# A change to a kernel

A Trainium2 kernel in Tile. Each change is traced through the code before it is run; then its result is given, and at the end why.

## The inputs

From the reference program:

~~~python
D_MODEL = 1024
BATCH = 1
SEQ = 1024
DEPTH = 1
CTX_LEN = 256
GRID_W = 64
EPS = 1e-6
N_MOD = 6
MLA_HEADS = 8
Q_LORA = 256
KV_LORA = 128
QK_NOPE = 128
QK_ROPE = 64
V_DIM = 128
ROPE_THETA = 10000.0
ATTN_SCALE = (QK_NOPE + QK_ROPE) ** -0.5
Q_BLOCK = 128
D_INNER = 2 * D_MODEL
SSD_HEADDIM = 64
SSD_HEADS = D_INNER // SSD_HEADDIM
SSD_GROUPS = 4
HEADS_PER_GROUP = SSD_HEADS // SSD_GROUPS
D_STATE = 128
CONV_W = 5
CONV_DIM = D_INNER + 2 * SSD_GROUPS * D_STATE
CHUNK = 128
D_FF = -(-8 * D_MODEL // (3 * 256)) * 256
IN_SIZES = (Q_LORA, KV_LORA, QK_ROPE, D_INNER, CONV_DIM, 2 * SSD_HEADS, 2 * D_MODEL)
D_IN_PROJ = sum(IN_SIZES)
kernel_name = "hybrid_mla_ssd_dit_layer"
_first_inputs = setup_inputs
_narrow_inputs = setup_inputs
~~~

The reference program's inputs, by name, type and shape:

~~~text
x: float32 [1, 1024, 1024]
c: float32 [1, 1024]
ctx: float32 [1, 256, 1024]
c_ctx: float32 [1024]
w_ada: float32 [1, 1024, 6144]
b_ada: float32 [1, 6144]
w_norm_mix: float32 [1, 1024]
w_in: float32 [1, 1024, 7680]
w_q_norm: float32 [1, 256]
w_uq: float32 [1, 256, 1536]
w_kv_norm: float32 [1, 128]
w_ukv: float32 [1, 128, 2048]
conv_w: float32 [1, 5, 3072]
conv_b: float32 [1, 3072]
dt_bias: float32 [1, 2, 32]
a_log: float32 [1, 2, 32]
d_skip: float32 [1, 32]
w_ssd_norm: float32 [1, 2048]
w_o_mla: float32 [1, 1024, 1024]
w_o_ssd: float32 [1, 2048, 1024]
w_out: float32 [1, 1024, 1024]
w_norm_ffn: float32 [1, 1024]
w_ffn_in: float32 [1, 1024, 5632]
w_ffn_down: float32 [1, 2816, 1024]
w_norm_final: float32 [1024]
~~~

## The kernel

This version passes the check below. Parts that the changes do not touch are left out, as marked.

~~~python
import math
from contextlib import ExitStack
import numpy as np
import concourse.bass as bass
import concourse.tile as tile
from concourse import mybir
from concourse._compat import with_exitstack
F32 = mybir.dt.float32
F32R = mybir.dt.float32r
BF16 = mybir.dt.bfloat16
AF = mybir.ActivationFunctionType
ALU = mybir.AluOpType
AX = mybir.AxisListType
PSUM = bass.MemoryType.PSUM
DRAM = bass.MemoryType.DRAM
P = 128
D = 1024
T = 1024
TCX = 256
NT = T // P
NC = NT + TCX // P
TA = T + TCX
KD = D // P
EPS = 1e-6
GRID_W = 64
H = 8
ROPE = 64
ATTN_SCALE = (128 + 64) ** -0.5
DIN = 2048
G = 4
R = 8
HD = 64
NST = 128
FF = 2816
NFF = FF // P
THETA = 10000.0
C_WMIX, C_WFFN, C_WFIN, C_WQN, C_WKVN = 0, 8, 16, 24, 26
C_CONVW, C_CONVB, C_WSSD, C_BADA, C_C, C_DSK = 27, 147, 171, 187, 235, 251
C_N = 267
K_ID, K_ONE, K_SEL2, K_UP, K_LO, K_CK, K_SK, K_CS = 0, 128, 256, 258, 386, 514, 770, 1026
K_N = 1026 + 2048
R_X, R_B = 0, 512
RA_N = 640
R_BT, R_CT, R_XD, R_SZ = 0, 128, 256, 768
RB_N = 1280
NU, NW, NE = 80, 20, 4
ZG_A, ZG_B, ZG_C, ZG_D, ZG_E = 0, 2, 5, 6, 0
@with_exitstack
def hybrid_layer(ctx, tc, ins, out):
    nc = tc.nc
    V, S, GP, PE, SY = nc.vector, nc.scalar, nc.gpsimd, nc.tensor, nc.sync
    def pool(name, bufs=1, space=None, side=None, es=ctx):
        kw = {"reuse_waits": "tile"}
        if space is not None:
            kw["space"] = space
        if space == DRAM:
            kw = {"space": DRAM}
        if side is not None:
            kw["side"] = side
        return es.enter_context(tc.tile_pool(name=name, bufs=bufs, **kw))
    cp = pool("const")
    esW = ExitStack()
    wp = pool("w", side="right", es=esW)
    dr = pool("dram", space=DRAM)
    xT_d = dr.tile([KD, P, T], F32, name="xT_d")
    mq_d = [dr.tile([4, P, TA], F32, name=f"mq_d{s}") for s in "hl"]
    csT_d = dr.tile([NT, 64, P], F32, name="csT_d")
    ra_d = [dr.tile([NC, P, RA_N], F32, name=f"ra_d{g}") for g in range(G)]
    rb_d = [dr.tile([NT, P, RB_N], F32, name=f"rb_d{g}") for g in range(G)]
    sb_d = [[dr.tile([P, 512], F32, name=f"sb_d{g}_{c}") for c in range(NT)] for g in range(G)]
    sf_d = [dr.tile([P, 512], F32, name=f"sf_d{g}") for g in range(G)]
    gT_d = [dr.tile([P, T], F32, name=f"gT_d{k}") for k in range(16)]
    oT_d = [dr.tile([P, T], F32, name=f"oT_d{k}") for k in range(H)]
    x1_d = [dr.tile([P, T], F32, name=f"x1_d{k}") for k in range(KD)]
    bt_d = [[dr.tile([P, 512], F32, name=f"bt_d{i}_{j}") for j in range(NFF // 2)] for i in range(7)]
    y2_d = [dr.tile([4, P, T], F32, name=f"y2_d{k}") for k in range(G)]
    kc = cp.tile([P, K_UP], F32, name="kc")
    cols = cp.tile([P, C_N], F32, name="cols")
# ... lines 79 to 83 left out
    epsc = cp.tile([P, 1], F32, name="epsc")
    V.memset(epsc, EPS)
    modt = cp.tile([P, 6, KD, 2], F32, name="modt")
    a1 = cp.tile([P, KD, 2], F32, name="a1")
    a2 = cp.tile([P, KD], F32, name="a2")
    def wload(src, scale=None):
        n = src.shape[-1]
        raw = wp.tile([P, n], F32, tag="wr", name="wraw", bufs=2)
        hi = wp.tile([P, n], F32R, tag="wh", name="whi", bufs=4)
        lo = wp.tile([P, n], F32R, tag="wl", name="wlo", bufs=4)
        SY.dma_start(raw, src)
        if scale is not None:
            r3 = raw.rearrange("p (k c) -> p k c", c=P)
            GP.tensor_tensor(r3, r3, bc3(scale, P), ALU.mult)
        S.activation(hi, raw, AF.Copy)
        V.tensor_tensor(lo, raw, hi, ALU.subtract)
        return hi, lo
# ... lines 101 to 111 left out
    wpos = [0]
    def wnext(ahead=2):
        i = wpos[0]
        wpos[0] += 1
        while len(wtiles) < min(i + 1 + ahead, len(wseq)):
            n, j, sc = wseq[len(wtiles)]
            wtiles.append(wload(ins[n][j], sc))
        return wtiles[i]
    def mm3(ps, sh, sl, mh, ml, first, last, more=False):
        PE.matmul(ps, lhsT=sh, rhs=mh, start=first, stop=False, skip_group_check=more)
        PE.matmul(ps, lhsT=sh, rhs=ml, start=False, stop=False, skip_group_check=more)
        PE.matmul(ps, lhsT=sl, rhs=mh, start=False, stop=last, skip_group_check=more)
    def bc3(ap, n):
        return ap.unsqueeze(2).to_broadcast([ap.shape[0], ap.shape[1], n])
    def hs(hf):
        return slice(hf * 512, hf * 512 + 512)
    def ada_cols(j, hf, pa, pc):
        S.activation(rows, pa, AF.Copy)
        for q in range(4):
            PE.matmul(pc[:, 2 * q : 2 * q + 2], lhsT=rows[:, q * P : q * P + P], rhs=sel2, start=True, stop=True)
        o = C_BADA + 8 * j + 4 * hf
        V.tensor_tensor(modt[:, j, 4 * hf : 4 * hf + 4], pc[:, 0:8].rearrange("p (b v) -> p b v", v=2),
                        bc3(cols[:, o : o + 4], 2), ALU.add)
    def ada_steps(j, wtile, pa, pc):
        for k in range(KD):
            w = wtile(ins["w_ada"][j * KD + k])
            i = k % 4
            for hf in range(2):
                PE.matmul(pa[hf][32 * i : 32 * i + 32, :], lhsT=lc[:, k, :], rhs=w[:, hs(hf)],
                          start=k < 4, stop=k >= 4, tile_position=(0, 32 * i))
            if k < KD - 1:
                yield
        for hf in range(2):
            ada_cols(j, hf, pa[hf], pc)
        yield
    def steps(it, n):
        for _ in range(n):
            if next(it, 0) == 0:
                return
    esH = ExitStack()
    hp = pool("hT", side="right", es=esH)
    hT = [[hp.tile([P, T], F32R, name=f"hT{s}{k}") for k in range(KD)] for s in "hl"]
    esHc = ExitStack()
    hcp = pool("hcT", side="right", es=esHc)
    hcT = [[hcp.tile([P, TCX], F32R, name=f"hcT{s}{k}") for k in range(KD)] for s in "hl"]
    esD = ExitStack()
    dp = pool("dtp", es=esD)
    dt_t = dp.tile([P, NC, 64], F32, name="dt_t")
    cs_t = dp.tile([P, NC, 64], F32, name="cs_t")
    wst_t = dp.tile([P, NC, 64], F32, name="wst_t")
    dec_t = dp.tile([P, NC, 64], F32, name="dec_t")
    lc = dp.tile([P, KD, 32], F32, name="lc")
    rows = dp.tile([P, 512], F32, name="rows")
    msk = dp.tile([P, 2 * P], F32, name="msk")
# ... lines 166 to 171 left out
    cs_ = ap_.tile([P, 16], F32, name="cs_")
# ... lines 173 to 177 left out
    def wada(src):
        na[0] += 1
        w = wp.tile([P, 1024], F32, tag=("wh", "wl")[na[0] % 2], name="wada", bufs=4)
        SY.dma_start(w, src)
        return w
    def ada_in(j, ps, wtile):
        return ada_steps(j, wtile, [ps.tile([P, 512], F32, tag="pa", name="pa", bufs=2) for _ in range(2)],
                         ps.tile([P, 512], F32, tag="pc", name="pc", bufs=1))
    def xraw(t):
        xr = ap_.tile([P, D], F32, tag="xr", name="xr", bufs=6)
        SY.dma_start(xr, ins["ctx"][(t - NT) * P : (t - NT + 1) * P] if t >= NT else ins["x"][t * P : t * P + P])
        return xr
    def xkeep(xr, xs):
        for q in range(2):
            pt = psA.tile([P, 512], F32, tag="ptx", name="ptx", bufs=2)
            for b in range(4):
                k = q * 4 + b
                PE.transpose(pt[:, b * P : b * P + P], xr[:, k * P : k * P + P], ident)
            S.activation(xs[:, q * 4 : q * 4 + 4], pt.rearrange("p (b l) -> p b l", l=P), AF.Copy)
    def xstore(t, xs):
        SY.dma_start(xT_d[:, :, t * P : t * P + P].rearrange("k p l -> p k l"), xs)
    def xscale(xr):
        st = ap_.tile([P, 2], F32, tag="st", name="st", bufs=12)
        sq = ap_.tile([P, D], BF16, tag="xsq", name="xsq", bufs=1)
        S.activation(sq, xr, AF.Square, accum_out=st[:, 0:1])
        S.activation(st[:, 1:2], st[:, 0:1], AF.Sqrt, scale=1.0 / D, bias=epsc)
        V.reciprocal(st[:, 1:2], st[:, 1:2])
        V.tensor_scalar(xr, xr, st[:, 1:2], None, ALU.mult)
    def modulated(hf, xn):
        n = len(xn) * P
        v = 0 if hf < 2 else 1
        for k in range(KD):
            pt = psA.tile([P, 512], F32, tag="pt", name="pt", bufs=3)
            for i, x_ in enumerate(xn):
                PE.transpose(pt[:, i * P : i * P + P], x_[:, k * P : k * P + P], ident)
            hf32 = ap_.tile([P, 512], F32, tag="hf32", name="hf32", bufs=2)
# ... lines 214 to 228 left out
    for t in range(4):
        xs_t.append(xp.tile([P, KD, P], F32, name=f"xs{t}"))
# ... lines 231 to 241 left out
    ck = bp.tile([P, NT, 32], F32, name="ck")
    sk = bp.tile([P, NT, 32], F32, name="sk")
    dtb = bp.tile([P, 64], F32, name="dtb")
    nega = bp.tile([P, 64], F32, name="nega")
    dr_ = bp.tile([P, NC, 64], F32, name="dr_")
    w1 = bp.tile([P, NC, 64], F32, name="w1")
    def misc_tile(t):
        c0 = 0 if t < NT else 256
        n = 512 - c0
        pm = psB.tile([P, 512], F32, tag="pm", name="pm", bufs=2)
# ... lines 252 to 259 left out
        mt = bp.tile([P, 512], F32, tag="mt", name="mt", bufs=3)
        st = bp.tile([P, 2], F32, tag="stb", name="stb", bufs=3)
        junk = bp.tile([P, 256], F32, tag="junkb", name="junkb", bufs=1)
# ... lines 263 to 274 left out
        if t < NT:
            r4 = bp.tile([P, 4, 32], F32, tag="r4", name="r4", bufs=2)
# ... lines 277 to 288 left out
    def misc_out(t, mt):
        b0 = 0 if t < NT else 2
        pt = psB.tile([P, 4, P], F32, tag="pt", name="ptb", bufs=1)
        for b in range(b0, 4):
            PE.transpose(pt[:, b, :], mt[:, b * P : b * P + P], ident)
        of = bp.tile([P, 4, P], F32, tag="of", name="of", bufs=2)
        oh = bp.tile([P, 4, P], F32R, tag="oh", name="oh", bufs=2)
        ol = bp.tile([P, 4, P], F32R, tag="ol", name="ol", bufs=2)
# ... lines 297 to 319 left out
    def xprep(t):
        if t < NT:
            xs = ap_.tile([P, KD, P], F32, tag="xs", name="xs", bufs=1)
            xkeep(xn_t[t], xs)
            xstore(t, xs)
        xscale(xn_t[t])
    pend = [None]
    def misc(t):
        mt = misc_tile(t)
        if pend[0] is not None:
            misc_out(*pend[0])
        pend[0] = (t, mt)
# ... lines 332 to 350 left out
    UW = T + 4 + TCX + 4
    def proj_block(w, pps):
        wh, wl = w
        for k in range(KD):
            c = slice(k * P, k * P + P)
            for hf in range(2):
                mm3(pps[hf], wh[:, c], wl[:, c], hT[0][k][:, hs(hf)], hT[1][k][:, hs(hf)], k == 0, k == KD - 1)
    def xbc_mm(b):
        w = wnext()
        pps = [ps1.tile([P, 512], F32, tag="pp", name="pp", bufs=5) for _ in range(2)]
        proj_block(w, pps)
        if b < 20:
            ppc = ps1.tile([P, 512], F32, tag="pp", name="ppc", bufs=5)
            for k in range(KD):
                c = slice(k * P, k * P + P)
                mm3(ppc[:, 0:TCX], w[0][:, c], w[1][:, c], hcT[0][k], hcT[1][k], k == 0, k == KD - 1)
            pps.append(ppc)
        return pps
# ... lines 369 to 374 left out
    S.activation(u_, ax, AF.Exp, scale=-1.0)
# ... lines 376 to 383 left out
    pcf = psB.tile([P, NC, 32], F32, tag="pm", name="pcf", bufs=2)
    pcb = psB.tile([P, NC, 32], F32, tag="pm", name="pcb", bufs=2)
# ... lines 386 to 389 left out
    for q in range(2):
        ptt = psB.tile([P, 5, 64], F32, tag="pm", name="ptt", bufs=2)
# ... lines 392 to 397 left out
    for q in range(2):
        pct = psB.tile([64, 4, P], F32, tag="pt", name="pct", bufs=1)
        for i in range(4):
            PE.transpose(pct[:, i, :], cs_t[:, q * 4 + i, :], ident)
        cst = bp.tile([64, 4, P], F32, tag="cst", name="cst", bufs=1)
# ... lines 403 to 405 left out
    esB.close()
    def h8(t_, dirn, g, t):
        o = dirn * 32 + g * R
        return t_[:, t, o : o + R]
    def v8(ap):
        return ap.rearrange("p (h q) -> p h q", q=HD)
    def weighted(g, t, dirn, xap):
        xw = sc.tile([P, 512], F32, tag="xw", name="xw", bufs=2)
        GP.tensor_tensor(v8(xw), v8(xap), bc3(h8(wst_t, dirn, g, t), HD), ALU.mult)
        return xw
    def chunk_state(g, t, dirn, s_prev, pst):
        sn = (s1p if dirn else sc).tile([P, 512], F32, tag=f"s{dirn}", name="sn", bufs=2)
        if s_prev is None:
            V.tensor_copy(sn, pst)
        else:
            GP.tensor_tensor(v8(sn), v8(s_prev), bc3(h8(dec_t, dirn, g, t), HD), ALU.mult)
            V.tensor_tensor(sn, sn, pst, ALU.add)
        return sn
    def split_lo(tag, src, lo=None):
        hi = s1p.tile([P, src.shape[-1]], F32R, tag=tag, name=tag, bufs=2)
        if lo is None:
            lo = src.bitcast(F32R)
        S.activation(hi, src, AF.Copy)
        V.tensor_tensor(lo, src, hi, ALU.subtract)
        return hi, lo
    def reverse_scan(g, new_ps):
# ... lines 432 to 434 left out
        def fetch(i):
            t, dirn = seq[i]
            if t not in cache or i > 3:
                xb = s1p.tile([P, RA_N], F32, tag="xb", name="xb", bufs=2)
                SY.dma_start(xb, ra_d[g][t])
                cache[t] = xb[:, R_X : R_X + 512], split_lo("bh", xb[:, R_B : R_B + P])
            xap, b_ = cache[t]
            xl = s1p.tile([P, 512], F32R, tag="xl", name="xl", bufs=2)
            return b_ + split_lo("xh", weighted(g, t, dirn, xap), xl)
# ... lines 444 to 455 left out
    with ExitStack() as es:
        p1 = pool("pc1", es=es)
        ps1b = pool("psC1b", space=PSUM, es=es)
        def ps_pt():
            return ps1b.tile([P, 512], F32, tag="pt", name="ptc", bufs=3)
        def xbc_conv(b, pps):
            nn = UW - 4 if b < 20 else T
            u = p1.tile([P, UW], F32, tag="u", name="u", bufs=2)
# ... lines 464 to 470 left out
            sv = p1.tile([P, UW - 4], F32, tag="sv", name="sv", bufs=2)
            def cw(j):
                o = C_CONVW + b * 5 + j
                return cols[:, o : o + 1]
# ... lines 475 to 479 left out
        def xbc_out(b, sv):
            sv3 = sv[:, 0:T].rearrange("p (c l) -> p c l", l=P)
            def trans(f_off, g):
                xt = p1.tile([P, NC, P], F32, tag="xt", name="xt", bufs=1)
                for q in range(3):
                    tl = range(4 * q, min(4 * q + 4, NC))
                    n = len(tl)
                    pt = ps_pt()
                    for i, t in enumerate(tl):
                        o = t * P if t < NT else T + 4 + (t - NT) * P
                        PE.transpose(pt[:, i * P : i * P + P], sv[:, o : o + P], ident)
                    (V.tensor_copy if q == 1 else S.copy)(
                        xt[:, 4 * q : 4 * q + n, :], pt[:, 0 : n * P].rearrange("p (c l) -> p c l", l=P))
                SY.dma_start(ra_d[g][:, :, f_off : f_off + P].rearrange("c p f -> p c f"), xt)
            def rb_store(off, src):
                SY.dma_start(rb_d[g][:, :, off : off + P].rearrange("c p f -> p c f"), src)
            if b < 16:
                g, bb = b // 4, b % 4
                trans(R_X + bb * P, g)
                xd = p1.tile([P, NT, P], F32, tag="xd", name="xd", bufs=1)
# ... lines 500 to 509 left out
        def ada_load():
            j, hf = halves[0]
            ws = []
            for k in range(KD):
                w = p1.tile([P, 512], F32, tag="wa2", name="wa2", bufs=8)
                S.dma_start(w, ins["w_ada"][j * KD + k][:, hs(hf)])
                ws.append(w)
            return ws
        def ada_half(ws):
            j, hf = halves.pop(0)
            pa = ps1.tile([P, 512], F32, tag="pp", name="pa", bufs=5)
            for k in range(KD):
                i = k % 4
                PE.matmul(pa[32 * i : 32 * i + 32, :], lhsT=lc[:, k, :], rhs=ws[k], start=k < 4, stop=k >= 4,
                          tile_position=(0, 32 * i))
            ada_cols(j, hf, pa, ps_pt())
# ... lines 526 to 570 left out
        for i in range(4):
            steps(scan, 3)
            steps(zg_steps(lambda: ps1.tile([P, 512], F32, tag="pp", name="pp", bufs=5),
                           lambda: p1.tile([P, T], F32, tag="xd", name="zt1", bufs=1)), 100)
# ... lines 575 to 577 left out
    with ExitStack() as es:
        p2 = pool("pc2", es=es)
        ps2 = pool("psC2", space=PSUM, es=es)
        def zg_all():
            for _ in range(28):
                yield from zg_steps(lambda: ps2.tile([P, 512], F32, tag="pp", name="pp2", bufs=3),
                                    lambda: p2.tile([P, T], F32, tag="zt", name="zt", bufs=1))
        zg = zg_all()
        def ld(tag, src, shape, bufs=2):
            t_ = p2.tile(shape, F32, tag=tag, name=tag, bufs=bufs)
            SY.dma_start(t_, src)
            return t_
        def load_in(i):
            g, t = i // NT, i % NT
            return dict(
                bc=ld("bc", rb_d[g][t][:, 0:R_XD], [P, R_XD], 4),
                cf=ld("cf", csT_d[t, g * R : g * R + R, :].partition_broadcast(P), [P, R, P]),
                cb=ld("cb", csT_d[t, 32 + g * R : 32 + g * R + R, :].partition_broadcast(P), [P, R, P]))
        def load_out(i, c):
            g, t = i // NT, i % NT
            c["sb"] = ld("sbt", sb_d[g][t], [P, 512])
            c["ra"] = ld("ra", ra_d[g][t], [P, RA_N])
            c["xz"] = ld("xz", rb_d[g][t][:, R_XD:RB_N], [P, RB_N - R_XD])
        def in_a(i, c):
# ... lines 602 to 604 left out
            c["xm"] = [p2.tile([P, 4, P], F32, tag="xm", name="xm", bufs=6) for _ in range(2)]
# ... lines 606 to 609 left out
            pg = ps2.tile([P, P], F32, tag="pg", name="pg", bufs=1)
            PE.matmul(pg, lhsT=bT, rhs=cT, start=True, stop=True)
            gw = p2.tile([P, 2, P], F32, tag="gw", name="gw", bufs=3)
# ... lines 613 to 622 left out
            ef = p2.tile([P, 2, 2, 2, P], F32, tag="ef", name="ef", bufs=3)
# ... lines 624 to 629 left out
        def in_b(i, c):
# ... lines 631 to 633 left out
            for hh in range(2):
                um = p2.tile([P, 4, P], F32, tag="um", name="um", bufs=3)
# ... lines 636 to 642 left out
        def out_a(i, c, sf):
# ... lines 644 to 647 left out
            for hh in range(2):
                py = ps2.tile([P, 2, 2, P], F32, tag="py", name="py", bufs=2)
# ... lines 650 to 654 left out
            if t < NT - 1:
                pst = ps2.tile([P, 512], F32, tag="pst", name="pst", bufs=1)
# ... lines 657 to 662 left out
            pyd = ps2.tile([P, 4, P], F32, tag="pyd", name="pyd", bufs=1)
# ... lines 664 to 672 left out
        def out_b(i, c):
            yt = p2.tile([P, 2, 2, P], F32, tag="yt", name="yt", bufs=2)
            V.tensor_tensor(yt, c["ef"][:, :, 0], c["pyd"].rearrange("p (a j) l -> p a j l", j=2), ALU.add)
            GP.tensor_tensor(yt, yt, c["xz"][:, R_SZ - R_XD : RB_N - R_XD].rearrange("p (a j l) -> p a j l", j=2, l=P), ALU.mult)
            return yt.rearrange("p a j l -> p (a j) l")
        def chunk_end(i, yt):
            g, t = i // NT, i % NT
            SY.dma_start(y2_d[g][:, :, t * P : t * P + P].rearrange("j p l -> p j l"), yt)
# ... lines 681 to 690 left out
        for i in range(n):
            if i % NT == 0:
                sf = sc.tile([P, 512], F32, tag="s0", name="sf", bufs=2)
                SY.dma_start(sf, sf_d[i // NT])
            c = cs.pop(i)
            steps(zg, ZG_A)
            sf = out_a(i, c, sf)
# ... lines 698 to 708 left out
        steps(zg, 1000)
    esD.close()
    esH.close()
    with ExitStack() as es:
        pf = pool("pd0", es=es)
        p3 = pool("pd1", es=es)
        pe_ = pool("pd2", es=es)
        pv_ = pool("pd3", es=es)
        psD = pool("psD", space=PSUM, es=es)
        def load2(pl, j, n, name):
            r_ = []
            for s_ in range(2):
                t_ = pl[s_].tile([P, n], F32R, name=name + "hl"[s_])
                SY.dma_start(t_.bitcast(F32), mq_d[s_][j][:, 0:n])
                r_.append(t_)
            return r_
        ckv = load2((pf, pe_), 2, TA, "ckv")
        cq = [load2((pe_, pe_), b, T, f"cq{b}") for b in range(2)]
        cs4 = pe_.tile([P, T], F32, name="cs4")
        sn2 = pe_.tile([P, T], F32, name="sn2")
        SY.dma_start(cs4, ins["consts"][:, K_CS : K_CS + T])
        SY.dma_start(sn2, ins["consts"][:, K_CS + T : K_CS + 2 * T])
        krh, krl = load2((p3, p3), 3, TA, "kr")
        wk = wnext()
        wv = wnext(1)
        kk, qq, vv, uq, qrs = {}, {}, {}, {}, {}
        def head_q(h, hf):
# ... lines 736 to 739 left out
            qh, ql = [p3.tile([P, 512], F32R, tag=n_, name=n_, bufs=2) for n_ in ("qh", "ql")]
            pq = psD.tile([P, T], F32, tag="sA", name="pq", bufs=2)
# ... lines 742 to 748 left out
            if pair:
                pr_ = pq[:, 512:1024]
                rt = p3.tile([P, 512], F32, tag="rt", name="rt", bufs=1)
                rs = wp.tile([P, 512], F32, tag="wr", name="rs", bufs=2)
# ... lines 753 to 756 left out
                qr = p3.tile([P, 2, 512], F32R, tag="qr", name="qr", bufs=2)
# ... lines 758 to 764 left out
        def head_k(h):
            kh = p3.tile([P, TA], F32R, tag="kh", name="kh", bufs=2)
            kl = p3.tile([P, TA], F32R, tag="kl", name="kl", bufs=2)
            pk = psD.tile([P, T], F32, tag="sA", name="pk", bufs=2)
            pkc = psD.tile([P, TCX], F32, tag="sB", name="pkc", bufs=1)
# ... lines 770 to 778 left out
        def pair_v(hh):
            vh = pv_.tile([P, NC, 256], F32R, tag="vh", name="vh", bufs=1)
            vl = pv_.tile([P, NC, 256], F32R, tag="vl", name="vl", bufs=1)
            c = slice(hh * 256, hh * 256 + 256)
            for q in range(3):
                tl = range(4 * q, min(4 * q + 4, NC))
                n = len(tl)
                pv = psD.tile([P, 4, 256], F32, tag="sA", name="pv", bufs=2)
# ... lines 787 to 793 left out
        def scores(h, qt, res):
# ... lines 795 to 797 left out
            sA = psD.tile([P, T], F32, tag="sA", name="sA", bufs=2)
            sB = psD.tile([P, TCX], F32, tag="sB", name="sB", bufs=1)
            mx = p3.tile([P, 8], F32, tag="mx", name="mx", bufs=4)
            for dst, ks in ((sB, slice(1024, 1280)), (sA[:, 0:512], slice(0, 512)), (sA[:, 512:1024], slice(512, 1024))):
# ... lines 802 to 806 left out
                if dst is sB:
                    pr = p3.tile([P, TA], F32, tag="pr", name="prob", bufs=3)
# ... lines 809 to 819 left out
        def transp(pr, pth, ptl, i):
            for q in range(3):
                tl = range(4 * q, min(4 * q + 4, NC))
                n = len(tl)
                pt = psD.tile([P, 4, P], F32, tag="tp", name="ptp", bufs=2)
                for a, t in enumerate(tl):
                    PE.transpose(pt[:, a, :], pr[:, t * P : t * P + P], ident)
                dh, dl = pth[:, 4 * q : 4 * q + n, i * P : i * P + P], ptl[:, 4 * q : 4 * q + n, i * P : i * P + P]
                S.activation(dh, pt[:, 0:n, :], AF.Copy)
                V.tensor_tensor(dl, pt[:, 0:n, :], dh, ALU.subtract)
                yield
        def pvmul(h, qp, v, pth, ptl):
            vh, vl = v
            c = slice((h % 2) * P, (h % 2) * P + P)
            po = psD.tile([P, 256], F32, tag="po", name="po", bufs=1)
            for t in range(NC):
                mm3(po, vh[:, t, c], vl[:, t, c], pth[:, t, :], ptl[:, t, :], t == 0, t == NC - 1)
                if t % 2 == 1 and t < NC - 1:
                    yield
            ob = p3.tile([P, 256], F32, tag="ob", name="ob", bufs=2)
            S.activation(ob, po, AF.Copy)
            S.dma_start(oT_d[h][:, qp * 256 : qp * 256 + 256], ob)
# ... lines 842 to 850 left out
        for i in range(n):
            h, qp = i // 4, i % 4
            h1, q1 = (i + 1) // 4, (i + 1) % 4
            pth = pv_.tile([P, NC, 256], F32R, tag="pth", name="pth", bufs=2)
            ptl = pv_.tile([P, NC, 256], F32R, tag="ptl", name="ptl", bufs=2)
# ... lines 856 to 867 left out
            if h + 1 < H:
# ... lines 869 to 872 left out
                if qp == 2:
                    head_q(h + 1, 1)
                if qp == 3 and h % 2 == 1:
                    steps(pv, 9)
                    pair_v((h + 1) // 2)
        steps(pv, 9)
    with ExitStack() as es:
        p4 = pool("pe", es=es)
        psE = pool("psE", space=PSUM, es=es)
        def u(name, dt=F32):
            return p4.tile([P, 512], dt, tag="u", name=name, bufs=NU)
        def ps():
            return psE.tile([P, 512], F32, tag="ps", name="pse", bufs=8)
        def split(src, new=u):
            hi, lo = new("hi", F32R), new("lo", F32R)
            S.activation(hi, src, AF.Copy)
            V.tensor_tensor(lo, src, hi, ALU.subtract)
            return hi, lo
        def load_half(src, hf, sums=None, fast=False):
            hi, lr = u("hi", F32R), u("lo", F32R)
            lo = lr.bitcast(F32)
            SY.dma_start(lo, src[:, hs(hf)])
            if sums is not None:
                sq_add(sums, hf, lo)
            if fast:
                V.tensor_copy(hi, lo)
            else:
                S.activation(hi, lo, AF.Copy)
            V.tensor_tensor(lr, lo, hi, ALU.subtract)
            return hi, lr
        def load_y2(k, hf):
            return load_half(y2_d[k // 4][k % 4], hf, ssy, k < 8 and k % 2 == 0)
        def sq_add(sums, hf, src, eng=None):
            if sums[hf] is None:
                sums[hf] = u("sqa")
                S.activation(sums[hf], src, AF.Square)
            else:
                sq = u("sq")
                S.activation(sq, src, AF.Square)
                (eng or GP).tensor_tensor(sums[hf], sums[hf], sq, ALU.add)
        def half(w, srcs, hf):
            pp = ps()
            n = len(srcs)
            for k in range(n):
                c = slice(k * P, k * P + P)
                mm3(pp, w[0][:, c], w[1][:, c], *srcs[k][hf], k == 0, k == n - 1)
            return pp
        def rstd_cols(src, n):
            pc = ps()
            for t in range(4):
                PE.matmul(pc[:, t : t + 1], lhsT=src[:, t * P : t * P + P], rhs=ones[:, 0:1], start=True, stop=True)
            rf = p4.tile([P, 4], F32, tag="rf", name="rf", bufs=4)
            S.activation(rf, pc[:, 0:4], AF.Sqrt, scale=1.0 / n, bias=epsc)
            V.reciprocal(rf, rf)
            return rf
        def to_rows(rf):
            pb = ps()
            for t in range(4):
                PE.matmul(pb[:, t * P : t * P + P], lhsT=rf[:, t : t + 1].to_broadcast([P, P]), rhs=ident,
                          start=True, stop=True)
            r_ = u("rst")
            S.activation(r_, pb, AF.Copy)
            return r_
        def ld(name, src, new=u):
            t_ = new(name)
            SY.dma_start(t_, src)
            return t_
        def gate(k):
            return [ld("gt", gT_d[k][:, hs(hf)]) for hf in range(2)]
        ssy = [None, None]
        acc = [[None, None] for _ in range(KD)]
        y2 = [[load_y2(k, 0)] for k in range(8)]
        for k in range(8):
            y2[k].append(load_y2(k, 1))
        y2b = []
        for d in range(KD):
            w = wnext()
            for hf in range(2):
                acc[d][hf] = u("acc")
                S.activation(acc[d][hf], half(w, y2, hf), AF.Copy)
                if d >= 4:
                    continue
                y2b.append([load_y2(8 + 2 * d + hf, 0)])
        for k in range(8):
            y2b[k].append(load_y2(8 + k, 1))
        oT = []
        gts = []
        def gated(d, hf, rss):
            gt = gts[d][hf]
            GP.tensor_tensor(gt, gt, rss, ALU.mult)
            GP.tensor_tensor(acc[d][hf], acc[d][hf], gt, ALU.mult)
        for d in range(KD):
            w = wnext()
            gts.append(gate(8 + d))
            for hf in range(2):
                V.tensor_tensor(acc[d][hf], acc[d][hf], half(w, y2b, hf), ALU.add)
# ... lines 969 to 975 left out
            if d >= 2:
                for hf in range(2):
                    gated(d, hf, rss[hf])
            oT.append([load_half(oT_d[d], 0)])
        for d in range(KD):
            oT[d].append(load_half(oT_d[d], 1))
        mg = []
        for d in range(KD):
            w = wnext()
            gt = gate(d)
            mg.append([])
            for hf in range(2):
                V.tensor_tensor(gt[hf], gt[hf], half(w, oT, hf), ALU.mult)
                V.tensor_tensor(gt[hf], gt[hf], acc[d][hf], ALU.add)
                mg[d].append(split(gt[hf]))
        sqa = [None, None]
        bx = [{} for _ in range(4)]
        bop = {}
        def out_block(hf, d):
            w = wnext()
            xr = ld("x1", xT_d[d][:, hs(hf)])
            V.scalar_tensor_tensor(xr, half(w, mg, hf), modt[:, 2, d, 0:1], xr, ALU.mult, ALU.add)
            sq_add(sqa, hf, xr, V if hf and d > 3 else GP)
            SY.dma_start(x1_d[d][:, hs(hf)], xr)
            return xr
        def h2_block(hf, d, x_, r_):
            h_ = u("h2")
            V.scalar_tensor_tensor(h_, x_, a2[:, d : d + 1], r_, ALU.mult, ALU.mult)
            S.activation(h_, h_, AF.Identity, bias=modt[:, 3, d, 0:1])
            bx[d % 4][(11 if d < 4 else 21) + hf] = h_
        xs_ = [out_block(0, d) for d in range(KD)]
        xt_ = []
        for d in range(KD):
            xt_.append(out_block(1, d))
            if d == 0:
                rc = rstd_cols(sqa[0], D)
            if d == 1:
                r1 = to_rows(rc)
            if d >= 2:
                h2_block(0, d - 2, xs_[d - 2], r1)
                bop[1 + (d - 2) // 4, (d - 2) % 4] = split(bx[(d - 2) % 4][11 if d < 6 else 21])
        for d in (6, 7):
            h2_block(0, d, xs_[d], r1)
            bop[2, d % 4] = split(bx[d % 4][21])
        esW.close()
        pw = pool("pw", side="right", es=es)
        def uw(name, dt=F32):
            return pw.tile([P, 512], dt, tag="uw", name=name, bufs=NW)
        def a_prep(i, q, get):
            if i == 7:
                V.tensor_tensor(q[21], q[11], q[21], ALU.subtract)
            elif i == 6:
                V.tensor_tensor(q[21], get(22), q[21], ALU.subtract)
            r_ = split(get({1: 11, 2: 12, 7: 21, 6: 21, 4: 22, 5: 11, 3: 12}[i]), uw)
            if i == 6:
                V.tensor_tensor(q[11], q[21], q[11], ALU.add)
                V.tensor_tensor(q[12], q[12], q[21], ALU.subtract)
            return r_
        A_NEW = {1: 11, 2: 12, 7: 21, 6: 22}
        A_ORDER = (1, 7, 6, 2, 5, 4, 3)
        def run(steps_, ahead, loads):
            at = [0, 0]
            for n_, (_, _, mm, post) in enumerate(steps_):
                for w, most in ((0, loads), (1, ahead)):
                    while at[w] < min(n_ + 1 + most, len(steps_)):
                        steps_[at[w]][w]()
                        at[w] += 1
                mm()
                post()
        acts = {}
        def act_sums(j):
            a11, a12 = acts.pop(j)
            a21, a22 = acts.pop(j + NFF // 2)
            t2, t1, t4 = u("t2"), u("t1"), u("t4")
            GP.tensor_tensor(a12, a22, a12, ALU.subtract)
            GP.tensor_tensor(t2, a12, a11, ALU.add)
            GP.tensor_tensor(t1, a22, t2, ALU.subtract)
            GP.tensor_tensor(t4, a21, t2, ALU.subtract)
            for i, t_ in ((1, a11), (2, a21), (7, a12), (6, t2), (4, t4), (5, t1), (3, a22)):
                SY.dma_start(bt_d[i - 1][j], t_)
        def ffn_pair(f):
            q, st, held = {}, {}, {}
            def get(k):
                if k not in q:
                    b_, o = (f if k < 20 else NFF + f), (0 if k in (11, 21) else 512)
                    q[k] = ld("wr", ins["w_ffn"][b_][:, o : o + 512])
                return q[k]
            def load(i):
                if i in A_NEW:
                    get(A_NEW[i])
            def prep(i):
                for i_ in A_ORDER[: A_ORDER.index(i) + 1] if i in (7, 6, 5, 3) else (i,):
                    if i_ not in held:
                        if i_ == 7:
                            get(21)
                        if i_ == 6:
                            get(12)
                        held[i_] = a_prep(i_, q, get)
            def mm(i):
                b = st["b", i] = ps() if i not in (2, 3) else st["b", {2: 1, 3: 5}[i]]
                ah, al = held[i]
                for k in range(4):
                    c = slice(k * P, k * P + P)
                    mm3(b, ah[:, c], al[:, c], *bop[i, k], k == 0 and i not in (2, 3), k == 3, i in (2, 3))
            def post(i):
                b = st["b", i]
                if i == 1:
                    st[1] = u("p1")
                    S.activation(st[1], b, AF.Copy)
                elif i == 2:
                    st[0] = u("sg")
                    S.activation(st[0], b, AF.Silu)
                elif i == 6:
                    V.tensor_tensor(st[1], st[1], b, ALU.add)
                    st[7] = u("u3")
                    V.tensor_tensor(st[7], st[1], st["b", 7], ALU.add)
                elif i == 4:
                    c = u("c21")
                    V.tensor_tensor(c, st[7], b, ALU.add)
                    GP.tensor_tensor(st[0], c, st[0], ALU.mult)
                elif i == 5:
                    st[5] = u("c22")
                    V.tensor_tensor(st[5], st[7], b, ALU.add)
                elif i == 3:
                    c = st[1]
                    V.tensor_tensor(c, c, b, ALU.add)
                    S.activation(c, c, AF.Silu)
                    GP.tensor_tensor(c, c, st[5], ALU.mult)
                    acts[f] = (st[0], c)
                    if f >= NFF // 2:
                        act_sums(f - NFF // 2)
            return {i: [(lambda f_=f_, i=i: f_(i)) for f_ in (load, prep, mm, post)] for i in range(1, 8)}
        pairs = [ffn_pair(f) for j in range(NFF // 2) for f in (j, j + NFF // 2)]
        ffn = [p_[i] for i in (1, 2, 7, 6, 4, 5, 3) for p_ in pairs[:NE]]
        ffn += [p_[i] for p_ in pairs[NE:] for i in (1, 7, 2, 6, 5, 4, 3)]
        def h2_rest():
            r_ = to_rows(rstd_cols(sqa[1], D))
            for d in range(KD):
                h2_block(1, d, xt_[d], r_)
                j = d % 4
                if d > 3:
                    q = bx[j]
                    V.tensor_tensor(q[12], q[22], q[12], ALU.subtract)
                    bop[7, j] = split(q[12])
            for j in range(4):
                q = bx[j]
                V.tensor_tensor(q[12], q[12], q[11], ALU.add)
                bop[6, j] = split(q[12])
            for i, k in ((4, 21), (5, 11), (3, 22)):
                for j in range(4):
                    q = bx[j]
                    if i != 3:
                        V.tensor_tensor(q[k], q[21] if i == 4 else q[22], q[12], ALU.subtract)
                    bop[i, j] = split(q[k])
        first = ffn[0][2]
        ffn[0][2] = lambda: (h2_rest(), first())
# ... lines 1132 to 1134 left out
        FINAL = {2: (0, 0), 4: (4, 0), 5: (4, 1), 3: (0, 1)}
        def fin_half(hf):
            rc = rstd_cols(sqf[hf], D)
            for t in range(4):
                for q in range(2):
                    pt = ps()
                    for i in range(4):
                        PE.transpose(pt[:, i * P : i * P + P], x1[q * 4 + i, hf][:, t * P : t * P + P], ident)
                    ot = u("ot")
                    if q == 0:
                        V.scalar_tensor_tensor(ot, pt, rc[:, t : t + 1], wfb[0], ALU.mult, ALU.mult)
                    else:
                        S.activation(ot, pt, AF.Copy, scale=rc[:, t : t + 1])
                        (GP if t % 2 == 0 else V).tensor_tensor(ot, ot, wfb[1], ALU.mult)
                    r0 = (hf * 4 + t) * P
                    SY.dma_start(out[r0 : r0 + P, q * 512 : q * 512 + 512], ot)
        def down():
            nj = NFF // 2
# ... lines 1153 to 1156 left out
            def geta(j):
                def get(k):
                    if k not in qa[j]:
                        t_ = j + (nj if k in (12, 22) else 0)
                        c = slice(512, 1024) if k > 20 else slice(0, 512)
                        qa[j][k] = ld("wr", ins["w_down"][t_][:, c])
                    return qa[j][k]
                return get
            def load(i, j):
                if i in A_NEW:
                    geta(j)(A_NEW[i])
                tb[i, j] = ld("tb", bt_d[i - 1][j])
                if i in FINAL and j < 4:
                    d, hf = FINAL[i][0] + j, FINAL[i][1]
                    x1[d, hf] = ld("x1", x1_d[d][:, hs(hf)])
                if i == 6 and j < 2:
                    wfb.append(ld("wfb", ins["w_norm_final"][j * 512 : j * 512 + 512].partition_broadcast(P)))
            def prep(i, j):
                held[i, j] = a_prep(i, qa[j], geta(j)) + split(tb.pop((i, j)), uw)
            def mm(i, j):
                if j == 0:
                    held[i] = [ps() for _ in range(4)]
                if i == 3 and j < nj - 4:
                    rows_ = [(p, j) for p in range(4)]
                elif i == 3 and j < nj - 1:
                    rows_ = []
                elif i == 3:
                    rows_ = [(p, j_) for p in range(4) for j_ in range(nj - 4, nj)]
                else:
                    rows_ = [(p, j) for p in range(4)]
                for p, j_ in rows_:
                    c = slice(p * P, p * P + P)
                    ah, al, bh, bl = held[i, j_]
                    mm3(held[i][p], ah[:, c], al[:, c], bh, bl, j_ == 0, j_ == nj - 1)
            def done(d, hf, c):
                x_ = x1[d, hf]
                V.scalar_tensor_tensor(x_, c, modt[:, 5, d, 0:1], x_, ALU.mult, ALU.add)
                sq_add(sqf, hf, x_, V)
            def post(i, j):
                if j < nj - 1:
                    return
                for p in range(4):
                    s, b = st[p], held[i][p]
                    if i == 1:
                        s[1] = u("p1")
                        S.activation(s[1], b, AF.Copy)
                    elif i == 2:
                        c = u("c11")
                        V.tensor_tensor(c, s[1], b, ALU.add)
                        done(p, 0, c)
                    elif i == 7:
                        s[7] = u("p7")
                        S.activation(s[7], b, AF.Copy)
                    elif i == 6:
                        V.tensor_tensor(s[1], s[1], b, ALU.add)
                        V.tensor_tensor(s[7], s[1], s[7], ALU.add)
                    elif i == 4:
                        c = u("c21")
                        V.tensor_tensor(c, s[7], b, ALU.add)
                        done(p + 4, 0, c)
                    elif i == 5:
                        V.tensor_tensor(s[7], s[7], b, ALU.add)
                        done(p + 4, 1, s[7])
                        V.tensor_tensor(s[1], s[1], b, ALU.add)
                    else:
                        V.tensor_tensor(s[1], s[1], b, ALU.add)
                        done(p, 1, s[1])
                if i == 4:
                    fin_half(0)
                if i == 3:
                    fin_half(1)
            return [[(lambda f_=f_, i=i, j=j: f_(i, j)) for f_ in (load, prep, mm, post)]
                    for i in (1, 2, 7, 6, 4, 5, 3) for j in range(nj)]
        run(ffn + down(), 3, 7)
def _consts():
    k = np.zeros((P, K_N), np.float32)
    i = np.arange(P)
    k[:, K_ID : K_ID + P] = np.eye(P)
    k[:, K_UP : K_UP + P] = i[:, None] <= i[None, :]
    k[:, K_LO : K_LO + P] = i[:, None] >= i[None, :]
    k[:, K_ONE : K_ONE + P] = 1.0
    k[:, K_SEL2] = i % 32 == 0
    k[:, K_SEL2 + 1] = i % 32 == 1
    t = np.arange(T)
    nf = ROPE // 4
    freqs = np.power(np.float32(THETA), -(np.arange(nf, dtype=np.float32) / np.float32(nf)))
    ang = np.concatenate([(t // GRID_W).astype(np.float32)[:, None] * freqs,
                          (t % GRID_W).astype(np.float32)[:, None] * freqs], axis=-1)
    cos, sin = np.cos(ang), np.sin(ang)
    k[:, K_CK : K_CK + 256] = cos.reshape(NT, P, 32).transpose(1, 0, 2).reshape(P, 256)
    k[:, K_SK : K_SK + 256] = sin.reshape(NT, P, 32).transpose(1, 0, 2).reshape(P, 256)
    k[:, K_CS : K_CS + T] = np.concatenate([cos.T] * 4, axis=0)
    k[:, K_CS + T : K_CS + 2 * T] = np.concatenate([sin.T, sin.T, -sin.T, -sin.T], axis=0)
    return k
def _layout(a):
    w_in = a["w_in"][0]
    def blk(w):
        kk, n = w.shape
        return w.reshape(kk // P, P, n // P, P).transpose(2, 1, 0, 3).reshape(n // P, P, kk)
    def col(v):
        return v.reshape(-1, P).T
    def tiles4(w):
        return w.reshape(-1, P, w.shape[1])
# ... lines 1260 to 1287 left out
def kernel(**inputs):
# ... lines 1289 to 1293 left out
    for name, a in arrays.items():
        ins[name] = nc.dram_tensor(name, a.shape, mybir.dt.from_np(a.dtype), kind="ExternalInput").ap()
    out = nc.dram_tensor("out", (T, D), F32, kind="ExternalOutput").ap()
# ... lines 1297 to 1301 left out
~~~

## The check

Each version is built for the chip and then run in the instruction-level simulator with its race detector on. The run must end, and the outputs must be finite and agree with the reference within bounds. A version can fail by a data race, a semaphore race, a deadlock, NaN or inf, wrong values, a read of memory that it has not written, or a refusal by the build. The simulator fills memory that was never written with NaN and refuses most reads of bytes that still belong to an earlier tile. Tile gives a tile its slot at its first write; tiles of one tag take their slots in the order in which the code first writes them, while other ready work may be reordered; a deadlock over slots is found when the kernel is built.

## Change 1, to the kernel above

~~~diff
--- before.py
+++ after.py
@@ -712,8 +712,8 @@
     with ExitStack() as es:
         pf = pool("pd0", es=es)
         p3 = pool("pd1", es=es)
-        pe_ = pool("pd2", es=es)
-        pv_ = pool("pd3", es=es)
+        pv_ = pool("pd2", es=es)
+        pe_ = pool("pd3", es=es)
         psD = pool("psD", space=PSUM, es=es)
         def load2(pl, j, n, name):
             r_ = []
@@ -888,10 +888,13 @@
             S.activation(hi, src, AF.Copy)
             V.tensor_tensor(lo, src, hi, ALU.subtract)
             return hi, lo
-        def load_half(src, hf, sums=None, fast=False):
-            hi, lr = u("hi", F32R), u("lo", F32R)
-            lo = lr.bitcast(F32)
-            SY.dma_start(lo, src[:, hs(hf)])
+        def fetch(src, hf):
+            lr = u("lo", F32R)
+            SY.dma_start(lr.bitcast(F32), src[:, hs(hf)])
+            return lr
+        def load_half(src, hf, sums=None, fast=False, lr=None):
+            lr = lr if lr is not None else fetch(src, hf)
+            hi, lo = u("hi", F32R), lr.bitcast(F32)
             if sums is not None:
                 sq_add(sums, hf, lo)
             if fast:
@@ -900,8 +903,10 @@
                 S.activation(hi, lo, AF.Copy)
             V.tensor_tensor(lr, lo, hi, ALU.subtract)
             return hi, lr
-        def load_y2(k, hf):
-            return load_half(y2_d[k // 4][k % 4], hf, ssy, k < 8 and k % 2 == 0)
+        def y2_src(k):
+            return y2_d[k // 4][k % 4]
+        def load_y2(k, hf, lr=None):
+            return load_half(y2_src(k), hf, ssy, k < 8 and k % 2 == 0, lr)
         def sq_add(sums, hf, src, eng=None):
             if sums[hf] is None:
                 sums[hf] = u("sqa")
@@ -941,9 +946,10 @@
             return [ld("gt", gT_d[k][:, hs(hf)]) for hf in range(2)]
         ssy = [None, None]
         acc = [[None, None] for _ in range(KD)]
-        y2 = [[load_y2(k, 0)] for k in range(8)]
+        raw = [fetch(y2_src(k), hf) for hf in range(2) for k in range(8)]
+        y2 = [[load_y2(k, 0, raw[k])] for k in range(8)]
         for k in range(8):
-            y2[k].append(load_y2(k, 1))
+            y2[k].append(load_y2(k, 1, raw[8 + k]))
         y2b = []
         for d in range(KD):
             w = wnext()
@@ -996,31 +1002,16 @@
             xr = ld("x1", xT_d[d][:, hs(hf)])
             V.scalar_tensor_tensor(xr, half(w, mg, hf), modt[:, 2, d, 0:1], xr, ALU.mult, ALU.add)
             sq_add(sqa, hf, xr, V if hf and d > 3 else GP)
-            SY.dma_start(x1_d[d][:, hs(hf)], xr)
+            S.dma_start(x1_d[d][:, hs(hf)], xr)
             return xr
         def h2_block(hf, d, x_, r_):
             h_ = u("h2")
             V.scalar_tensor_tensor(h_, x_, a2[:, d : d + 1], r_, ALU.mult, ALU.mult)
             S.activation(h_, h_, AF.Identity, bias=modt[:, 3, d, 0:1])
             bx[d % 4][(11 if d < 4 else 21) + hf] = h_
-        xs_ = [out_block(0, d) for d in range(KD)]
-        xt_ = []
-        for d in range(KD):
-            xt_.append(out_block(1, d))
-            if d == 0:
-                rc = rstd_cols(sqa[0], D)
-            if d == 1:
-                r1 = to_rows(rc)
-            if d >= 2:
-                h2_block(0, d - 2, xs_[d - 2], r1)
-                bop[1 + (d - 2) // 4, (d - 2) % 4] = split(bx[(d - 2) % 4][11 if d < 6 else 21])
-        for d in (6, 7):
-            h2_block(0, d, xs_[d], r1)
-            bop[2, d % 4] = split(bx[d % 4][21])
-        esW.close()
-        pw = pool("pw", side="right", es=es)
+        pws = []
         def uw(name, dt=F32):
-            return pw.tile([P, 512], dt, tag="uw", name=name, bufs=NW)
+            return pws[0].tile([P, 512], dt, tag="uw", name=name, bufs=NW)
         def a_prep(i, q, get):
             if i == 7:
                 V.tensor_tensor(q[21], q[11], q[21], ALU.subtract)
@@ -1033,15 +1024,24 @@
             return r_
         A_NEW = {1: 11, 2: 12, 7: 21, 6: 22}
         A_ORDER = (1, 7, 6, 2, 5, 4, 3)
-        def run(steps_, ahead, loads):
-            at = [0, 0]
+        at = [0, 0]
+        def fill(steps_, w, n_):
+            while at[w] < min(n_, len(steps_)):
+                steps_[at[w]][w]()
+                at[w] += 1
+        def run(steps_, ahead, loads, pieces):
             for n_, (_, _, mm, post) in enumerate(steps_):
-                for w, most in ((0, loads), (1, ahead)):
-                    while at[w] < min(n_ + 1 + most, len(steps_)):
-                        steps_[at[w]][w]()
-                        at[w] += 1
+                fill(steps_, 0, n_ + 1 + loads)
+                fill(steps_, 1, n_ + 1 + ahead)
                 mm()
                 post()
+                if pieces:
+                    pieces.pop(0)()
+                for st_ in [x for x in late if x[0] <= n_]:
+                    st_[1]()
+                    late.remove(st_)
+                now[0] = n_
+        late, now = [], [0]
         acts = {}
         def act_sums(j):
             a11, a12 = acts.pop(j)
@@ -1051,8 +1051,11 @@
             GP.tensor_tensor(t2, a12, a11, ALU.add)
             GP.tensor_tensor(t1, a22, t2, ALU.subtract)
             GP.tensor_tensor(t4, a21, t2, ALU.subtract)
-            for i, t_ in ((1, a11), (2, a21), (7, a12), (6, t2), (4, t4), (5, t1), (3, a22)):
-                SY.dma_start(bt_d[i - 1][j], t_)
+            def store(fs):
+                for i, t_ in fs:
+                    SY.dma_start(bt_d[i - 1][j], t_)
+            late.append((now[0] + 2, lambda: store(((1, a11), (2, a21)))))
+            late.append((now[0] + 6, lambda: store(((7, a12), (6, t2), (4, t4), (5, t1), (3, a22)))))
         def ffn_pair(f):
             q, st, held = {}, {}, {}
             def get(k):
@@ -1108,27 +1111,6 @@
         pairs = [ffn_pair(f) for j in range(NFF // 2) for f in (j, j + NFF // 2)]
         ffn = [p_[i] for i in (1, 2, 7, 6, 4, 5, 3) for p_ in pairs[:NE]]
         ffn += [p_[i] for p_ in pairs[NE:] for i in (1, 7, 2, 6, 5, 4, 3)]
-        def h2_rest():
-            r_ = to_rows(rstd_cols(sqa[1], D))
-            for d in range(KD):
-                h2_block(1, d, xt_[d], r_)
-                j = d % 4
-                if d > 3:
-                    q = bx[j]
-                    V.tensor_tensor(q[12], q[22], q[12], ALU.subtract)
-                    bop[7, j] = split(q[12])
-            for j in range(4):
-                q = bx[j]
-                V.tensor_tensor(q[12], q[12], q[11], ALU.add)
-                bop[6, j] = split(q[12])
-            for i, k in ((4, 21), (5, 11), (3, 22)):
-                for j in range(4):
-                    q = bx[j]
-                    if i != 3:
-                        V.tensor_tensor(q[k], q[21] if i == 4 else q[22], q[12], ALU.subtract)
-                    bop[i, j] = split(q[k])
-        first = ffn[0][2]
-        ffn[0][2] = lambda: (h2_rest(), first())
         x1 = {}
         wfb = []
         sqf = [None, None]
@@ -1193,6 +1175,8 @@
                 V.scalar_tensor_tensor(x_, c, modt[:, 5, d, 0:1], x_, ALU.mult, ALU.add)
                 sq_add(sqf, hf, x_, V)
             def post(i, j):
+                if i == 5 and j == 3:
+                    fin_half(0)
                 if j < nj - 1:
                     return
                 for p in range(4):
@@ -1221,13 +1205,54 @@
                     else:
                         V.tensor_tensor(s[1], s[1], b, ALU.add)
                         done(p, 1, s[1])
-                if i == 4:
-                    fin_half(0)
                 if i == 3:
                     fin_half(1)
             return [[(lambda f_=f_, i=i, j=j: f_(i, j)) for f_ in (load, prep, mm, post)]
                     for i in (1, 2, 7, 6, 4, 5, 3) for j in range(nj)]
-        run(ffn + down(), 3, 7)
+        allsteps = ffn + down()
+        xs_ = [out_block(0, d) for d in range(KD)]
+        xt_ = []
+        for d in range(KD):
+            xt_.append(out_block(1, d))
+            if d == 0:
+                rc = rstd_cols(sqa[0], D)
+            if d == 1:
+                r1 = to_rows(rc)
+            if d >= 2:
+                h2_block(0, d - 2, xs_[d - 2], r1)
+                bop[1 + (d - 2) // 4, (d - 2) % 4] = split(bx[(d - 2) % 4][11 if d < 6 else 21])
+            if d >= 4:
+                fill(allsteps, 0, d - 3)
+        esW.close()
+        pws.append(pool("pw", side="right", es=es))
+        fill(allsteps, 1, 2)
+        for d in (6, 7):
+            h2_block(0, d, xs_[d], r1)
+            bop[2, d % 4] = split(bx[d % 4][21])
+        r2 = []
+        def second(j):
+            for d in (j, j + 4):
+                h2_block(1, d, xt_[d], r2[1])
+            q = bx[j]
+            V.tensor_tensor(q[12], q[22], q[12], ALU.subtract)
+            bop[7, j] = split(q[12])
+        def t2_(j):
+            q = bx[j]
+            V.tensor_tensor(q[12], q[12], q[11], ALU.add)
+            bop[6, j] = split(q[12])
+        def t4_(j):
+            q = bx[j]
+            V.tensor_tensor(q[21], q[21], q[12], ALU.subtract)
+            bop[4, j] = split(q[21])
+        def t1_(j):
+            q = bx[j]
+            V.tensor_tensor(q[11], q[22], q[12], ALU.subtract)
+            bop[5, j] = split(q[11])
+        def b22_(j):
+            bop[3, j] = split(bx[j][22])
+        pieces = [lambda: r2.append(rstd_cols(sqa[1], D)), lambda: r2.append(to_rows(r2[0]))]
+        pieces += [(lambda f_=f_, j=j: f_(j)) for f_ in (second, t2_, t4_, t1_, b22_) for j in range(4)]
+        run(allsteps, 3, 7, pieces)
 def _consts():
     k = np.zeros((P, K_N), np.float32)
     i = np.arange(P)
~~~

### Trace

1. Hunks in order.
 - Pools `pd2`/`pd3`: `pv_` and `pe_` swap stack position. Sizes unchanged.
 - `fetch` split out of `load_half`: tag `u`, the `lo` tile and its SY DMA.
 - `y2_src` split out of `load_y2`, which takes a pre-fetched `lr`.
 - `raw`: 16 `u` tiles fetched before any `hi`.
 - `out_block`: the `x1_d` store moves from SY to S. The `xs_`/`xt_` loops move to the end.
 - `pws`: `pw` held in a list.
 - `fill`, `run`, `late`, `now`: shared cursor `at`, one `piece` per step, delayed stores.
 - `act_sums`: the seven `bt_d` stores become two delayed groups.
 - `h2_rest` removed, replaced by 22 `pieces` writing `bx`, `bop`.
 - `fin_half(0)`: from the end of `i == 4` to `post(5, 3)`.
 - Tail: early `fill(allsteps, 0, d - 3)` loads, then `pw`, then `fill(allsteps, 1, 2)`.

2. Pool swap. `load2` names its pools by variable, so every tile still goes to the pool object it went to before; only addresses change. The total on that side is the same sum. Waits for reuse of those bytes by `pe` are Tile's. Nothing here alters a value.

3. `raw`. The comprehension yields `hf` 0, k 0..7, then `hf` 1, k 0..7. `raw[k]` and `raw[8 + k]` therefore match `load_y2(k, 0, ...)` and `load_y2(k, 1, ...)`. Each `lr` is written by `SY.dma_start(lr.bitcast(F32), ...)` before `S.activation(hi, lo, ...)` or `V.tensor_copy(hi, lo)` reads it, and `V.tensor_tensor(lr, lo, hi, ...)` overwrites in place as before. Slots: 16 `lo`, 16 `hi`, 2 sums and a transient `sq`, about 35 of 80. `load_half(oT_d[d], 0)` has `lr=None` and fetches itself.

4. S-queue store. `S.dma_start(x1_d...)` is an SBUF-to-DRAM copy; the Trainium skill lists the scalar queue as HWDGE, fit for plain copies. The reader is the SY load `ld("x1", x1_d[d]...)` in `down`. Do different queues leave this unordered? Queue order would not order it, since completion is not FIFO; but `x1_d[k]` is a Tile DRAM tile written earlier in the trace, so Tile puts the completion wait on the load. Closed.

5. Early loads. At d = 4, 5, 6, 7 `fill(allsteps, 0, 1..4)` calls `load(1)` of pairs 0..3, each `get(11)` into `u`. No `uw` is used there. `fill(allsteps, 1, 2)` is the first use of `uw`, and follows `pws.append(...)`. `out_block(1, 7)`, the last printed `wnext` user, precedes `esW.close()`. `a_prep`, `at`, `late`, `now` are all bound before their first call. The cursor enters `run` at `at = [4, 2]`, so no step is loaded or prepared twice.

6. Does `bop` exist when each `mm` reads it? The first 28 steps are i = 1 (0-3), 2 (4-7), 7 (8-11), 6 (12-15), 4 (16-19), 5 (20-23), 3 (24-27). Piece n is popped at the end of step n: 0 rstd, 1 rows, 2-5 `second`, 6-9 `t2_`, 10-13 `t4_`, 14-17 `t1_`, 18-21 `b22_`.
 - bop[1] is written in the d = 2..5 trips; bop[2] in d = 6, 7 and the following (6, 7) loop. Both precede `run`.
 - bop[7] complete at 5, needed at 8. bop[6] at 9, needed at 12. bop[4] at 13, needed at 16. bop[5] at 17, needed at 20. bop[3] at 21, needed at 24.
 Each is three steps early. `fill` of preps touches only weights, not `bop`.

7. Values. `second(j)` writes `bx[j][12]` and `bx[j][22]` through `h2_block(1, j)` and `(1, j + 4)`, then q12 = q22 - q12. `t2_`: q12 += q11. `t4_`: q21 -= q12. `t1_`: q11 = q22 - q12. `b22_`: q22. This is the removed arithmetic in the same per-j order; q11 is read in `t2_` before `t1_` overwrites it. `r2[1]` is appended at piece 1, before `second(0)`.

8. Delayed stores: can a `tb` load be traced before its store? `now[0]` still holds n - 1 during step n, so groups go out at the end of n + 1 and n + 5. Let L be the ffn step count. The last pair's `post(3)` runs at L - 1, so bt_d[0][10], bt_d[1][10] are stored at L and the other five at L + 4. A load at index m is issued at the start of step m - 7. `load(1, 10)` is index L + 10, issued at L + 3, after L. `load(2, 10)` is L + 21, issued at L + 14. `load(7, 10)` is L + 32, issued at L + 25, after L + 4. For j = 9, the store is at L - 14 and the load at L + 2. Every load follows its store in the trace, and `late` drains inside `down`.

9. Do the longer lives overfill the 80 `u` slots? Live after step n (bop + bx + raw weights + state):
 - n = 5: 24 + 16 + 13 + 6 = 59.
 - n = 9: 32 + 16 + 15 + 8 = 71.
 - n = 13: 40 + 12 + 11 + 10 = 73.
 - n = 15: 44 + 8 + 9 + 12 = 73.
 - n = 21: 56 + 0 + 4 + 12 = 72.
 - n = 25, with three sum tiles: 56 + 4 + 13 = 73.
 - n = 28, two delayed groups of five: 56 + 4 + 11 = 71.
 A transient or two keeps this below 80. Before `run`: at the loop end about 16 mg + 2 xs + 8 xt + 6 h2 + 12 bop + 4 weights plus a few, near 51. In `down` at (5, 3): 15 weights, 8 tb, 12 x1, 8 state, wfb and sums, near 46. Tag `uw` keeps ahead = 3: at most 16 of 20 in `down`.

10. PSUM. `ps` has 8 banks. Steps 0-7 hold four i = 1 banks plus rstd or rows transients. `fin_half(0)` at `post(5, 3)` holds four i = 5 accumulators, leaving four banks for `pc` and the rotating `pt`. Could a transpose or `start=True` clear an open accumulation's bits? The skill limits the cleared zero region to the bank written, and two live tiles never share a bank, so the i = 5 sums survive.

11. Inputs of `fin_half(0)`. `done(p + 4, 0, c)` at (4, 10) is the last writer of `x1[*, 0]` and `sqf[0]`, eleven or more steps' worth of trace before the i = 5 finals; `wfb` came with the i = 6 loads. `done(..., 1, ...)` at (5, 10) writes only hf = 1. Correction: (5, 3) is four steps after (4, 10), still later, so the order stands.

12. The left-out opening lines of `down` set up its dictionaries and cannot be checked; their call still precedes `run`. Weighing: no fault found. The riskiest access is the read of `bt_d[0][10]` at L + 3, closed by `late.append((now[0] + 2, ...))` issuing its store at L; next is the `u` count, about 73 of 80. The forecast is a pass, with residual doubt on slot pressure.

Verdict before the run: it passes the check (chance of passing: 84 in 100).

### Result

The version passed the check. It also gave the right result on a Trainium2 chip.

## Why change 1 passed

A near version produced NaN or inf:

~~~text
NonfiniteError: bt_d0_10_153 has 65536 nan elements, 100%
~~~

From that version to this one:

~~~diff
--- before.py
+++ after.py
@@ -1052,8 +1052,9 @@
             GP.tensor_tensor(t1, a22, t2, ALU.subtract)
             GP.tensor_tensor(t4, a21, t2, ALU.subtract)
-            def store():
-                for i, t_ in ((1, a11), (2, a21), (7, a12), (6, t2), (4, t4), (5, t1), (3, a22)):
+            def store(fs):
+                for i, t_ in fs:
                     SY.dma_start(bt_d[i - 1][j], t_)
-            late.append((now[0] + 6, store))
+            late.append((now[0] + 2, lambda: store(((1, a11), (2, a21)))))
+            late.append((now[0] + 6, lambda: store(((7, a12), (6, t2), (4, t4), (5, t1), (3, a22)))))
         def ffn_pair(f):
             q, st, held = {}, {}, {}
~~~

The weak point is the delayed store of `bt_d[0][10]` against its load. Let L be the number of ffn steps. The last pair's `post(3)` runs at step L - 1 with `now[0]` = L - 2, since `now[0] = n_` is set last. The `now[0] + 2` group is therefore stored at the end of step L, the `now[0] + 6` group at the end of L + 4. `fill(steps_, 0, n_ + 1 + loads)` with `loads` 7 issues `load(1, 10)`, index L + 10, at the start of L + 3. The store is traced first, so Tile has a write for the load to wait on.

The near version put all seven stores in one `late.append((now[0] + 6, store))`. The store then came at the end of L + 4, after the load at L + 3, which read DRAM nobody had written. The message fits: `bt_d0_10_153` is `bt_d[0][10]`, and 128 × 512 = 65536 elements, all NaN.

Only that tile is early. `load(1, 9)` at L + 2 follows the single store at L - 10, and `load(2, 10)` comes at L + 14. The deciding rule is from the code: trace order sets who writes first. The message confirms it.

The trace in hindsight. The forecast was right. Step 8 decided it: stores at L and L + 4, the load at L + 3, all recounted and correct. It is also the one load that the near version read too early.

One false step: step 9 says "8 tb" at (5, 3). Loads reach (5, 10) and preps (5, 6), so after the preps four `tb` tiles wait, not eight; the error is on the safe side and the 80 slots still hold. The other counts there (59, 71, 73, 73, 72, 73, 71) recount.

The pass settles the doubt over `u` slots and the unseen opening lines of `down`. Steps 6 and 7, on `bop` readiness and values, hold from printed lines.

To carry over. When stores are deferred by a step count while their loads run ahead by another, compute both steps for the last producer and the first consumer across the phase boundary: a load traced before its store reads unwritten DRAM.
